# A change to a kernel

A Trainium2 kernel in Tile. Each change is traced through the code before it is run; then its result is given, and at the end why.

## The inputs

From the reference program:

~~~python
D_MODEL = 2048
BATCH = 1
SEQ = 256
DEPTH = 1
MEM_LEN = 256
RMS_EPS = 1e-6
MLSTM_HEADS = 4
MLSTM_WIDTH = D_MODEL // 2
MLSTM_V_DIM = MLSTM_WIDTH // MLSTM_HEADS
MLSTM_QK_DIM = MLSTM_V_DIM // 2
MLSTM_QK_WIDTH = MLSTM_HEADS * MLSTM_QK_DIM
MLSTM_CHUNK = 64
GATE_SOFTCAP = 15.0
RWKV_WIDTH = D_MODEL // 2
RWKV_HEAD = 64
RWKV_HEADS = RWKV_WIDTH // RWKV_HEAD
RWKV_DECAY_RANK = 64
RWKV_A_RANK = 64
RWKV_GATE_RANK = 160
RWKV_GN_EPS = 64e-5
MLSTM_COLS = (MLSTM_QK_WIDTH, MLSTM_QK_WIDTH, MLSTM_WIDTH, MLSTM_WIDTH, MLSTM_HEADS, MLSTM_HEADS)
RWKV_COLS = (RWKV_WIDTH, RWKV_WIDTH, RWKV_WIDTH, RWKV_DECAY_RANK, RWKV_A_RANK, RWKV_GATE_RANK)
MLSTM_TOTAL = sum(MLSTM_COLS)
RWKV_TOTAL = sum(RWKV_COLS)
GATE_TOTAL = 2 * D_MODEL
IN_COLS = MLSTM_TOTAL + RWKV_TOTAL + GATE_TOTAL
XATTN_HEADS = 4
XATTN_HEAD_DIM = 128
XATTN_WIDTH = XATTN_HEADS * XATTN_HEAD_DIM
D_FF = 4 * D_MODEL
CONV_WIDTH = 3
kernel_name = "hybrid_mlstm_rwkv7_gated_xattn_convffn"
~~~

The reference program's inputs, by name, type and shape:

~~~text
x: float32 [1, 256, 2048]
mem: float32 [1, 256, 2048]
mix_pre_norm: float32 [1, 2048]
w_in: float32 [1, 2048, 10536]
mlstm_b_i: float32 [1, 4]
mlstm_b_f: float32 [1, 4]
mlstm_head_norm: float32 [1, 1024]
rwkv_mu: float32 [1, 3360]
rwkv_w0: float32 [1, 1024]
rwkv_w_up: float32 [1, 64, 1024]
rwkv_a0: float32 [1, 1024]
rwkv_a_up: float32 [1, 64, 1024]
rwkv_g_up: float32 [1, 160, 1024]
rwkv_k_k: float32 [1, 1024]
rwkv_k_a: float32 [1, 1024]
rwkv_r_k: float32 [1, 16, 64]
rwkv_ln_g: float32 [1, 1024]
rwkv_ln_b: float32 [1, 1024]
w_branch_a: float32 [1, 1024, 2048]
w_branch_b: float32 [1, 1024, 2048]
w_mix_out: float32 [1, 2048, 2048]
mix_post_norm: float32 [1, 2048]
xattn_pre_norm: float32 [1, 2048]
mem_norm: float32 [1, 2048]
xattn_wq: float32 [1, 2048, 512]
xattn_wkv: float32 [1, 2048, 1024]
xattn_wo: float32 [1, 512, 2048]
xattn_post_norm: float32 [1, 2048]
ffn_pre_norm: float32 [1, 2048]
ffn_w_up: float32 [1, 2048, 16384]
ffn_conv_w: float32 [1, 3, 16384]
ffn_conv_b: float32 [1, 16384]
ffn_w_down: float32 [1, 8192, 2048]
ffn_post_norm: float32 [1, 2048]
~~~

## The kernel

This version passes the check below. Parts that the changes do not touch are left out, as marked.

~~~python
import math
from contextlib import ExitStack
import numpy as np
import concourse.bass as bass
import concourse.tile as tile
from concourse import mybir
F32 = mybir.dt.float32
F32R = mybir.dt.float32r
AF = mybir.ActivationFunctionType
ALU = mybir.AluOpType
AX = mybir.AxisListType
P = 128
D = 2048
S = 256
# ... lines 15 to 40 left out
        self.eng, self.fixed, self.per, self.spent = eng, fixed, per, 0.0
# ... lines 42 to 71 left out
    def add(self, gen, chain=0, phase=0, back=False, ahead_of=None, free=False):
# ... lines 73 to 96 left out
        for _ in range(n):
# ... lines 98 to 113 left out
def _layer(ctx, tc, nc, d, dbg):
# ... lines 115 to 118 left out
    wp = ctx.enter_context(tc.tile_pool(name="wp", bufs=4))
    mp = ctx.enter_context(tc.tile_pool(name="mp", bufs=1))
    pp = ctx.enter_context(tc.tile_pool(name="pp", bufs=4, space=bass.MemoryType.PSUM))
    def U(name, shape=None, dt=F32):
        return mp.tile(shape or [P, 8, S], dt, tag="U", bufs=7, name=name)
    def T2(name, shape=None, dt=F32):
        return mp.tile(shape or [P, 2, S], dt, tag="T2", bufs=6, name=name)
    def big(name, shape=None, dt=F32):
        return mp.tile(shape or [P, KD, S], dt, tag="big", bufs=2, name=name)
    def hT(name):
        return mp.tile([P, KD, S], F32R, tag="hT", bufs=2, name=name)
    def C(name, tag, shape=None, dt=F32):
        return mp.tile(shape or [P, S], dt, tag=tag, bufs=1, name=name)
    def small(name, shape, bufs=2):
        return mp.tile(shape, F32, tag="sm_" + name, bufs=bufs, name=name)
    def acc(name, shape=None):
        return pp.tile(shape or [P, 512], F32, tag="acc", bufs=4, name=name)
    def aux(name, shape=None):
        return pp.tile(shape or [P, 512], F32, tag="aux", bufs=4, name=name)
    def mm(out, lhsT, rhs, start=True, stop=True):
        pe.matmul(out, lhsT, rhs, start=start, stop=stop, skip_group_check=True)
    def keep_warm(n):
        q = aux("warm", [P, P])
        for _ in range(n):
# ... lines 143 to 151 left out
    def ccol(n, w, o=0):
        return con[:, CC[n] + o:CC[n] + o + w]
    ident = ccol("id", 128)
    E2 = [slice(0, 64), slice(64, 128)]
# ... lines 156 to 185 left out
    def bc(ap, n):
        return ap.unsqueeze(1).broadcast_to((ap.shape[0], n, ap.shape[1]))
# ... lines 188 to 263 left out
    def block(kind, srcs, xs, evac, before=None, cols=512, pool_=None, pre=None, bankwise=False, tail=0):
        blocks.append(dict(kind=kind, srcs=srcs, xs=xs, evac=evac, before=before, cols=cols,
                           pool=pool_ or acc, pre=pre, task=None, bankwise=bankwise, tail=tail))
# ... lines 267 to 269 left out
    class Feed:
        def __init__(self, order):
# ... lines 272 to 274 left out
            self.sm = [big(f"w0{i}", [P, 4, 2, 512]) for i in range(2)]
        def begin(self):
            r = self.raw[0] = self.sm[0][:, 0]
# ... lines 278 to 283 left out
        def dma(self, upto):
            while self.nd <= min(upto, len(self.src) - 1):
                s = self.src[self.nd]
                if self.nd < 8:
                    r = self.sm[self.nd // 4][:, self.nd % 4]
                else:
                    r = wp.tile(list(s.shape), F32, tag="raw", bufs=4, name="raw")
# ... lines 291 to 302 left out
        def hi(self, upto):
            while self.ns <= min(upto, len(self.src) - 1):
# ... lines 305 to 307 left out
                nc.scalar.copy(wh, r)
                self.st[self.ns] = [wh, None]
                self.ns += 1
        def first(self):
            r, wh, wl = self.raw.pop(0), self.staged("wh", self.src[0], 0), self.staged("wl", self.src[0], 0)
            nc.vector.tensor_copy(wh[:, 0], r[:, 0])
            for kj in range(2):
                x_split(0, kj)
                if kj:
                    nc.scalar.copy(wh[:, 1], r[:, 1])
# ... lines 318 to 320 left out
        def early(self, i):
            r = self.raw.pop(i)
            wh, wl = self.staged("wh", r, i), self.staged("wl", r, i)
            nc.vector.tensor_copy(wh, r)
            nc.vector.tensor_sub(wl, r, wh)
            self.st[i] = [wh, wl]
            self.ns, self.nl = i + 1, i + 1
# ... lines 328 to 350 left out
    def visits():
        out = []
        for b in blocks:
            n = len(b["srcs"])
            if b is xv:
                out.append((b, 0, 2))
            elif b is xq_:
                out += [(b, 0, n), (xv, 2, len(xv["srcs"]))]
            elif b is entry[0]:
                out += [(v, c, c + 1) for c in range(n) for v in entry]
            elif b is not entry[1]:
                out.append((b, 0, n))
        return out
    def run():
# ... lines 365 to 372 left out
        for b, c0, c1 in order:
            if c0 == 0:
# ... lines 375 to 380 left out
                for _ in range(n):
                    if b["pool"] is acc:
                        if len(ring) >= 4:
                            side.need(ring[-4]["task"])
                        ring.append(b)
                    o = b["pool"](b["kind"], [P, 2, S] if b["kind"] == "fm" or b is xv else None)
                    b["banks"].append(o[:, 0:b["cols"]] if b["cols"] < 512 else o)
                if b["bankwise"]:
                    b["apart"] = aux("fm", [P, S])
# ... lines 390 to 396 left out
            for ci, s in enumerate(srcs):
# ... lines 398 to 401 left out
                if twin and b is entry[0]:
                    feed.early(i + 2)
# ... lines 404 to 410 left out
                for kj in range(s.shape[1]):
                    xh, xl = b["xs"](k) if kj else ahead
                    first, last = k == 0, k == nk - 1
                    if b["kind"] == "fm":
                        steps = []
                        for m in range(nm):
                            o = banks[m // 2][:, m % 2]
                            a, c = wh[:, kj, m * P:(m + 1) * P], wl[:, kj, m * P:(m + 1) * P]
                            steps.append([(o, a, xh, first and m % 2 == 0, False), (o, c, xh, False, last),
# ... lines 420 to 425 left out
                        elif entry and b is entry[0] and k < 4:
                            steps = [[v[0] for v in steps], [v[1] for v in steps], [v[2] for v in steps]]
                        elif b is blocks[0] and k < 4:
# ... lines 429 to 434 left out
                    elif b is xv:
# ... lines 436 to 449 left out
            if nt:
# ... lines 451 to 453 left out
                for s in tail:
                    w = feed.st.pop(i)
                    for kj in range(s.shape[1]):
                        steps.append((w[0][:, kj], w[1][:, kj]) + tuple(ahead[len(steps)]))
# ... lines 458 to 492 left out
            if end:
                b["task"] = side.add(b["evac"](banks))
                if b is xq_ or b is xk:
                    side.need(b["task"])
                pend.append(b["task"])
# ... lines 498 to 528 left out
    M, tasks = {}, {}
    flip = [0]
    def PR():
        flip[0] += 1
        if flip[0] % 2:
            M["pr"] = C("pr", "bg1", [P, 2, 2, S])
        return M["pr"][:, 1 - flip[0] % 2]
    def shiftmix(out, pr, mi, rows=slice(0, P)):
        act.activation(out[rows], pr[rows], AF.Copy, scale=om[rows, mi:mi + 1])
        dve.scalar_tensor_tensor(out[rows, 1:S], pr[rows, 0:S - 1], pcol("mu", mi)[rows], out[rows, 1:S],
                                 op0=ALU.mult, op1=ALU.add)
    def statistic():
        dve.tensor_scalar(om, pcol("mu", 0, 27), -1.0, 1.0, op0=ALU.mult, op1=ALU.add)
        dve.tensor_scalar(oka, pcol("ka", 0, 8), -1.0, 1.0, op0=ALU.mult, op1=ALU.add)
# ... lines 543 to 545 left out
        yield from st0.finish(3)
    def sm_evac(ps):
        s1, s2 = T2("smw"), C("smr", "mt1", [P, 2, 96])
# ... lines 549 to 554 left out
        for _ in range(3):
            yield
        pr, p2 = aux("smT", [P, 2, S]), aux("smT", [P, S])
# ... lines 558 to 562 left out
        wa, gl = C("wa", "m0"), T2("gl")
# ... lines 564 to 568 left out
        R = [T2("rows") for _ in range(4)]
        M["rows"] = R
        tasks["gates"] = side.add(gates(), chain=1)
        act.copy(R[0][0:4, 0], p2[32:36])
        act.copy(R[0][0:4, 1], p2[64:68])
# ... lines 574 to 576 left out
    def sm_rest(wa, gl0, gl1):
        hid = [C("xw", "mt1", dt=F32R), C("xa", "mt0", dt=F32R)]
        uh, ul = U("uh", [P, 2, 1024], F32R), C("ul", "au0", [P, 1024], F32R)
        for i, h in enumerate(hid):
            act.copy(h[E2[i]], wa[E2[i]])
            dve.tensor_sub(h[E2[1 - i]], wa[E2[i]], h[E2[i]])
            act.copy(uh[E2[i], i], up[E2[i]])
            yield
            act.copy(uh[E2[1 - i], i], up[E2[i]])
            if i == 0:
                ud = C("ud", "au1", [P, 1024], F32R)
                nc.scalar.copy(ud, up)
                dve.spent += 1135.0
# ... lines 590 to 592 left out
        outs = [("lw", "w0"), ("at", "a0")]
        for name, bias in outs:
            M[name] = U(name)
        for _ in range(4):
            yield
        for p2 in range(4):
            qs = [aux("zwa", [P, 2, S]) for _ in range(2)]
            cs = [slice((p2 * 2 + j) * P, (p2 * 2 + j + 1) * P) for j in range(2)]
            for i in range(2):
                for j in range(2):
                    mm(qs[i][:, j], uh[:, i, cs[j]], hid[i], start=(j == 0), stop=False)
            for j in range(2):
                for i in range(2):
                    mm(qs[i][:, j], ul[E2[i], cs[j]], hid[i][E2[i]], start=False)
            for i, (name, bias) in enumerate(outs):
                for j in range(2):
                    p = p2 * 2 + j
                    act.activation(M[name][:, p], qs[i][:, j], AF.Sigmoid, bias=pcol(bias, p))
# ... lines 611 to 620 left out
    def gates():
        act.copy(id4, con[0:4, 0:4])
# ... lines 623 to 631 left out
        dve.tensor_scalar(R[0], R[0], CAP, None, op0=ALU.mult)
# ... lines 633 to 638 left out
        dve.scalar_tensor_tensor(R[4], R[4], -1.0, R[5], op0=ALU.mult, op1=ALU.add)
        yield
        dve.tensor_tensor_scan(R[5], seg[0:4], R[4], 0.0, op0=ALU.mult, op1=ALU.add)
        dve.tensor_scalar(R[2], seg[0:4], 1.0, 1e30, op0=ALU.subtract, op1=ALU.mult)
# ... lines 643 to 662 left out
        for dq in (1, 2, 3):
            for c in range(4):
                if c < dq:
                    dve.tensor_scalar(csr[dq][:, c], cl4[:, c], wsum[:, c, dq:dq + 1], None, op0=ALU.add)
                elif c < 2 * (dq // 2) + 2:
                    pool.tensor_copy(csr[dq][:, c], cl4[:, c])
            yield
        for _ in range(4):
            yield
        fl = lambda v: v.rearrange("p c t -> p (c t)")
        q8 = aux("gcol", [P, 8, 4])
# ... lines 674 to 679 left out
        pw = U("pw", [P, 4, 384])
        M["pw"] = pw
        g2 = T2("g2", dt=F32R)
        split(g2[0:4, 0], g2[0:4, 1], R[6])
        for _ in range(4):
            yield
        qs = [aux("gbc", [P, 2, S]) for _ in range(2)]
        for h2, q in enumerate(qs):
            for j in range(2):
                sel = id4[:, h2 * 2 + j:h2 * 2 + j + 1].broadcast_to((4, P))
                mm(q[:, j], sel, g2[0:4, 0], stop=False)
                mm(q[:, j], sel, g2[0:4, 1], start=False)
        for h2, q in enumerate(qs):
# ... lines 693 to 701 left out
        for o in (0, 256):
            for e in range(2):
                v = pw[E2[e], :, o + e * 64:o + e * 64 + 64]
                dve.tensor_mul(v, v, bc(ccol("im", 64)[E2[e]], 4))
            pool.memset(pw[E2[1], :, o:o + 64], 0.0)
        yield
    pce = cp.tile([P, 8, 4], F32, name="pce")
    def r_evac(hf):
        def gen(ps):
            if hf == 0:
                yield from statistic()
                M["rr"] = U("rr")
            for g in range(2):
                pr = PR()
                dve.tensor_mul(pr, ps[g], bc(st0.rb, 2))
                yield
                for j in range(2):
                    p = hf * 4 + g * 2 + j
                    shiftmix(M["rr"][:, p], pr[:, j], p)
                yield
        return gen
    def k_evac(hf):
        def gen(ps):
            if hf == 0:
                M["KR"] = big("KR", [P, 8, 4, 2, 64])
                M["BK"] = big("BK", [P, 8, 4, 2, 64])
            kr = M["BK"].rearrange("p a c s t -> p a (c s t)")
            for g in range(2):
                pr = PR()
                dve.tensor_mul(pr, ps[g], bc(st0.rb, 2))
# ... lines 732 to 741 left out
    def k_group(p0):
        yield from side.patience(tasks["smr"], 60)
        KR, BK, at, lw, rr = M["KR"], M["BK"], M["at"], M["lw"], M["rr"]
        ss = slice(p0, p0 + 2)
        yield from side.patience(tasks["gates"], 60)
        if p0 == 0:
            tables("natural_log_exp_and_others")
        if p0 % 4:
            kt = U("kt", [P, 4, 2, S])
            k2, kk, nr, ep = (kt[:, i] for i in range(4))
        else:
            kt = [C("kt", f"au{i}", [P, 2, 2, S]) for i in range(2)]
            k2, kk, nr, ep = (kt[i // 2][:, i % 2] for i in range(4))
        kr = BK.rearrange("p a c s t -> p a (c s t)")[:, ss, 0:S]
        f8 = lambda v: v.rearrange("p a (c t) -> p (a c) t", c=4)
        KR8, BK8 = (v[:, ss].rearrange("p a c s t -> p (a c) s t") for v in (KR, BK))
        cum = lw[:, ss]
        for j in range(2):
            dve.tensor_tensor_scan(cum[:, j], seg, cum[:, j], 0.0, op0=ALU.mult, op1=ALU.add)
# ... lines 761 to 763 left out
        q = yield from head_sums("ssk", nr)
# ... lines 765 to 770 left out
        for j in range(2):
            act.activation(k2[:, j], at[:, p0 + j], AF.Identity, scale=pcol("ka", p0 + j), bias=oka[:, p0 + j:p0 + j + 1])
        dve.tensor_mul(kk, kk, nr)
        dve.tensor_mul(KR8[:, :, 1], f8(rr[:, ss]), f8(ep))
        dve.scalar_tensor_tensor(KR8[:, :, 0, 1:64], f8(kk)[:, :, 1:64], -1.0, f8(ep)[:, :, 0:63],
                                 op0=ALU.mult, op1=ALU.mult)
        dve.tensor_scalar(KR8[:, :, 0, 0], f8(kk)[:, :, 0], -1.0, None, op0=ALU.mult)
        pool.tensor_copy(pce[:, ss], ep.rearrange("p a (c t) -> p a c t", c=4)[:, :, :, 63])
        dve.tensor_mul(k2, kr, k2)
        yield
        act.activation(nr, cum, AF.Exp, scale=-DECAY)
        dve.tensor_mul(kk, kk, at[:, ss])
        yield
        for e in range(2):
            dve.tensor_mul(BK8[E2[e], :, e], f8(kk)[E2[e]], f8(nr)[E2[e]])
            dve.tensor_mul(BK8[E2[e], :, 1 - e], f8(k2)[E2[e]], f8(nr)[E2[e]])
        yield
        for j in range(2):
            dve.scalar_tensor_tensor(rr[:, p0 + j], rr[:, p0 + j], pcol("rk", p0 + j), k2[:, j], op0=ALU.mult, op1=ALU.mult)
        yield
    def head_sums(name, v):
        h, l = T2("hsh", dt=F32R), T2("hsl", dt=F32R)
        yield
        split(h, l, v)
        for _ in range(4):
            yield
        q = aux(name, [P, 2, S])
        for j in range(2):
            mm(q[:, j], bones, h[:, j], stop=False)
            mm(q[:, j], bones, l[:, j], start=False)
        return q
    def inverses():
        yield from side.patience(tasks["k"], 60)
# ... lines 804 to 824 stand in the diff
                    for e in range(2):
                        mm(qs[hf][e][:, j], flat(BK[E2[e], hf * 4 + j, c]), flat(KR[E2[e], hf * 4 + j, c]))
            for hf in range(2):
                for e in range(2):
                    nc.scalar.copy(gr[hf][:, e], qs[hf][e][:, :, 64:128])
                    nc.vector.tensor_mul(ab[hf][:, e], qs[hf][e][:, :, 0:64], bc(sm, 4))
            if c == 0:
                yield
            for hf in range(2):
# ... lines 834 to 840 stand in the diff
                dve.spent += 900.0
                yield
# ... lines 843 to 864 stand in the diff
            dve.tensor_tensor(o, A[:, j + 1:32, j].unsqueeze(2).broadcast_to((P,) + n),
                              L[:, j, 0:j + 1].unsqueeze(1).broadcast_to((P,) + n), op=ALU.mult)
            dve.tensor_add(L[:, j + 1:32, 0:j + 1], L[:, j + 1:32, 0:j + 1], o)
            if j % 2:
                yield
        dve.spent += 1135.0
        yield
        nc.vector.transpose(flat(M["cmt"][:, 0]), L.rearrange("p c i -> p i c"))
        M["m0"] = C("m", "m0", [P, 2, 4, 32])
        for hf in range(2):
            nc.vector.tensor_copy(M["m0"][:, hf], M["cmt"][:, 0, :, hf * 4:hf * 4 + 4].rearrange("p s j -> p j s"))
        dve.transpose(flat(M["cmt"][:, 1]), flat(L))
        M["inv"] = True
        start_rwkv()
        yield
    def start_rwkv():
        if M.get("inv") and ("v", 0) in M and ("v", 1) in M and "r" not in tasks:
            tasks["r"] = side.add(rwkv(), chain=GAP, phase=5)
    def v_evac(hf):
        def gen(ps):
            if hf == 0:
                M["vT"], M["vt"] = U("vT"), U("vt", [P, 2, 1024])
            for g in range(2):
                p0 = hf * 4 + g * 2
                pr = PR()
                dve.tensor_mul(pr, ps[g], bc(st0.rb, 2))
# ... lines 891 to 894 left out
            for _ in range(4):
                yield
            qs = [aux("vt", [P, 4, 128]) for _ in range(2)]
            for t in range(2):
                for j in range(4):
                    pe.transpose(qs[t][:, j], M["vT"][:, hf * 4 + j, t * P:(t + 1) * P], ident)
            for t in range(2):
                act.copy(M["vt"][:, t, hf * 512:(hf + 1) * 512], qs[t])
# ... lines 903 to 905 left out
            tasks["bon", hf] = side.add(bonus(hf), back=True, ahead_of=tasks["inv"])
        return gen
    def bonus(hf):
        yield from side.patience(tasks["k"], 60)
        M["bv"] = M["vT"]
        for g in range(2):
            p0 = hf * 4 + g * 2
            q = yield from head_sums("bon", M["rr"][:, p0:p0 + 2])
            dve.tensor_mul(M["bv"][:, p0:p0 + 2], q, M["vT"][:, p0:p0 + 2])
            yield
    T = [cp.tile([P, 4, 64], F32, name=f"T{hf}") for hf in range(2)]
    GAP = 3
    def rwkv():
        KR, BK, vt, cmt = M["KR"], M["BK"], M["vt"], M["cmt"]
        sm, im = ccol("sm", 64), ccol("im", 64)
        flat = lambda ap: ap.rearrange("p a t -> p (a t)")
        bd = bc(ccol("bd", 64), 4).rearrange("p j (b s) -> p j b s", b=2)
        H = range(2)
        heads = [(hf, j, e) for hf in H for j in range(4) for e in H]
        bg = C("bg", "bg0", [P, 2, 512])
        bkt = [bg[:, hf].rearrange("p (j t) -> p j t", j=4) for hf in H]
        gr = M["gr"]
        ab, uv = M["ab"], [v[:, 1] for v in M["au"]]
        m0, m1 = M["m0"], C("m", "m1", [P, 2, 4, 32])
# ... lines 930 to 954 stand in the diff
        def inverse(c, hf, k):
            return cmt[:, k, :, c * 8 + hf * 4:c * 8 + hf * 4 + 4].rearrange("p s j -> p j s")
        def diagonal(c):
            for hf in H:
                dve.tensor_copy(m0[:, hf], inverse(c, hf, 0))
        def transposed(c):
            for hf in H:
                dve.tensor_mul(mt[hf].rearrange("p j (b s) -> p j b s", b=2),
                               inverse(c, hf, 1).unsqueeze(2).broadcast_to((P, 4, 2, 32)), bd)
        def values(c):
            for hf in H:
                v = vt[E2[c % 2], c // 2, hf * 512:(hf + 1) * 512].rearrange("p (j e v) -> p e j v", j=4, e=2)
                for e in H:
                    act.copy(uv[hf][E2[1 - e], e], v[:, e])
        def carried(c):
            for hf in H:
                for e in H:
                    act.copy(ab[c][hf][E2[e], e], KR[E2[e], hf * 4:hf * 4 + 4, c, 0])
                    act.copy(uv[hf][E2[e], e], T[hf][E2[e]])
        def quarter(name, c, js, more):
            q = aux(name, [P, 512])
            if more:
                turn(q[:, 256:512].rearrange("p (j t) -> p j t", j=2), c, 1, js)
            return q, q[:, 0:256].rearrange("p (h j s) -> p h j s", h=2, j=4)
        def level1(c, q, v, more):
            for hf, j, e in heads:
                mm(v[quart[1][e], hf, j], ab[c][hf][quart[0][e], e, j, 32:64], m0[quart[0][e], hf, j])
            def evac():
                act.copy(m1[quart[1][0]], v[quart[1][0]])
                dve.tensor_copy(m1[quart[1][1]], v[quart[1][1]])
                if more:
                    act.copy(flat(bkt[1][:, 0:2]), q[:, 256:512])
            return evac
        dve.spent += 350.0
        transposed(0)
        values(0)
        yield
        level1(0, *quarter("lv1", 0, (0, 1), True), True)()
# ... lines 993 to 999 stand in the diff
            for hf, j, e in heads:
                r = slice(0, P) if c else E2[1 - e]
# ... lines 1002 to 1008 stand in the diff
                for e in H:
                    r = quart[0][e]
                    dve.tensor_copy(mt[hf][r, :, 32:64], v[r, hf])
                    act.copy(uv[hf][E2[e], e], x[E2[e], hf])
            if more:
                act.copy(flat(bkt[1][:, 2:4]), q[:, 256:512])
            for f in ev:
                f()
            yield
            if more:
                diagonal(c + 1)
            yield
            if c == 2:
                yield from turned(0, ysb_done)
                yield
            q = aux("U", [P, 2, 4, 64])
            ev = []
# ... lines 1026 to 1032 stand in the diff
                act.copy(uv[hf][E2[0], 0], q[E2[0], hf])
                dve.tensor_copy(uv[hf][E2[1], 1], q[E2[1], hf])
            if more:
                act.copy(bkt[0], qb)
            for f in ev:
                f()
            yield
            if more:
                transposed(c + 1)
            yield
            if more:
                lv1 = quarter("lv1", c + 1, (0, 1), c + 1 < 3)
                q = aux("Tn", [P, 2, 4, 64])
                for hf, j, e in heads:
# ... lines 1047 to 1053 stand in the diff
            f = level1(c + 1, *lv1, c + 1 < 3) if more else None
            if more:
                for hf in H:
                    pcb = pce[:, hf * 4:hf * 4 + 4, c].unsqueeze(2).broadcast_to((P, 4, 64))
                    if c:
                        dve.tensor_add(T[hf], T[hf], q[:, hf])
                        dve.tensor_mul(T[hf], T[hf], pcb)
# ... lines 1061 to 1077 stand in the diff
                carried(c + 1)
            yield
            if c % 2:
                ysb_done = ysb
                yield from norm(ysb, [gr[hf][1].rearrange("p e j t -> p (e j) t") for hf in H])
        yield from turned(1, ysb)
        tasks["hb"] = side.add(hb_split(), back=True)
    def norm(ysb, sqs):
        for hf, y in enumerate(ysb):
            mean = small("gm", [P, 8])
            dve.tensor_reduce(mean, y, axis=AX.X, op=ALU.add)
            dve.tensor_scalar(mean, mean, -1.0 / 64, None, op0=ALU.mult)
            dve.tensor_add(y, y, mean.unsqueeze(2).broadcast_to((P, 8, 64)))
            act.activation(sqs[hf], y, AF.Square)
            yield
        rs = []
        for hf in range(2):
            var = small("gv", [P, 8])
            dve.tensor_reduce(var, sqs[hf], axis=AX.X, op=ALU.add)
            rs.append(small("gr", [P, 8]))
            rstd_of(rs[hf], var, 64, GN_EPS)
        yield
        for hf, y in enumerate(ysb):
            dve.tensor_mul(y, y, rs[hf].unsqueeze(2).broadcast_to((P, 8, 64)))
        yield
    def turned(tt, ysb):
        for hf in range(2):
            side.need(tasks["bon", hf])
        qs = [aux("yT", [P, 4, 128]) for _ in range(2)]
        for hf, y in enumerate(ysb):
            for j in range(4):
                pe.transpose(qs[hf][:, j], y[:, j * 2:j * 2 + 2].rearrange("p a b -> p (a b)"), ident)
        for hf in range(2):
            for j in range(4):
                p = hf * 4 + j
                o = M["bv"][:, p, tt * P:(tt + 1) * P]
                dve.scalar_tensor_tensor(o, qs[hf][:, j], pcol("lng", p), o, op0=ALU.mult, op1=ALU.add)
        yield
    def q_evac(i):
        def gen(ps):
            if i == 0:
                yield from side.patience(tasks["k"], 12)
                M["qk"] = U("qk")
            qk = M["qk"]
            for g in range(2):
                o = qk[:, i * 4 + g * 2:i * 4 + g * 2 + 2]
                if i == 0:
                    dve.tensor_mul(o, ps[g], bc(st0.rb, 2))
                else:
                    dve.scalar_tensor_tensor(o, ps[g], 128 ** -0.5, bc(st0.rb, 2), op0=ALU.mult, op1=ALU.mult)
                yield
            if i == 1:
                side.need(tasks["gates"])
                for h2 in range(2):
                    qs = [aux("sc", [P, 384]) for _ in range(2)]
                    for h in (h2 * 2, h2 * 2 + 1):
                        for jt in range(2):
                            mm(qs[h % 2][:, jt * 256:jt * 256 + 256 - jt * 128], qk[:, 4 + h, jt * 128:(jt + 1) * 128],
                               qk[:, h, jt * 128:256])
                    for h in (h2 * 2, h2 * 2 + 1):
                        dve.tensor_mul(M["pw"][:, h], M["pw"][:, h], qs[h % 2])
                    yield
        return gen
    def vm_evac(n):
        def gen(ps):
            if n == 0:
                M["vm"] = U("vm", [P, 2, 1024])
# ... lines 1145 to 1148 left out
    def o_evac(n):
        def gen(ps):
            if n == 0:
                side.need(tasks["bon", 1])
                M["so"] = U("so", [P, 2, 1024])
# ... lines 1154 to 1162 left out
    def mlstm():
        pw, vm, so = M["pw"], M["vm"], M["so"]
        M["pws"] = T2("pws")
        dve.tensor_add(M["pws"].rearrange("p a b -> p (a b)").rearrange("p (h q) -> p h q", h=4),
                        pw[:, :, 128:256], pw[:, :, 256:384])
        for t in range(2):
            js = [0] if t == 0 else [0, 1]
            qd = aux("den", [P, 4])
# ... lines 1171 to 1175 left out
            qn = [aux("num", [P, 2, 256]) for _ in range(2)]
# ... lines 1177 to 1186 left out
            for h in range(4):
                if h % 2 == 0:
                    jk = T2("jk")
# ... lines 1190 to 1194 left out
            for h in range(4):
                o = so[:, t, h * 256:(h + 1) * 256]
                dve.scalar_tensor_tensor(o, qn[h // 2][:, h % 2], r[:, h:h + 1], o, op0=ALU.mult, op1=ALU.mult)
            yield
        ha = [U(f"ha{i}", dt=F32R) for i in range(2)]
        M["ha"] = ha
        for k4 in range(2):
            qs = [aux("haT", [P, 2, S]) for _ in range(2)]
            for j in range(4):
                for t in range(2):
                    k = k4 * 4 + j
                    pe.transpose(qs[j // 2][:, j % 2, t * P:(t + 1) * P], so[:, t, k * P:(k + 1) * P], ident)
            for j in range(4):
                k = k4 * 4 + j
                split_gain(ha[0][:, k], ha[1][:, k], qs[j // 2][:, j % 2], pcol("hn", k))
            yield
    def hb_split():
        need_ha()
        gl0, gl1 = M["gl"]
        gup = [C("gup", f"au{i}", [P, 2, 512]) for i in range(2)]
# ... lines 1215 to 1217 left out
        hb = [U(f"hb{i}", dt=F32R) for i in range(2)]
        M["hb"] = hb
        gs, g3 = T2("gs", dt=F32R), C("g3", "m0", dt=F32R)
        split(gs[:, 0], gs[:, 1], gl0)
        act.copy(g3[0:32], gl1[0:32])
        dve.tensor_sub(g3[32:64], gl1[0:32], g3[0:32])
        act.copy(g3[64:96], gl1[0:32])
        yield
        yield
        for p2 in range(4):
            if p2 % 2 == 0:
                w = gup[p2 // 2]
                wh, wl = C("gwh", "bg0", [P, 2, 512], F32R), C("gwl", "bg1", [P, 512], F32R)
                split(wh[:, 0], wl, w[:, 0])
                act.copy(wh[0:32, 1], w[0:32, 1])
                dve.tensor_sub(wh[64:96, 1], w[0:32, 1], wh[0:32, 1])
                act.copy(wh[32:64, 1], w[0:32, 1])
                for _ in range(4):
                    yield
            s2 = slice(p2 * 2, p2 * 2 + 2)
            q = aux("zg", [P, 2, S])
# ... lines 1239 to 1244 left out
            for j in range(2):
                p = p2 * 2 + j
                dve.scalar_tensor_tensor(M["bv"][:, p], M["bv"][:, p], pcol("lnb", p), q[:, j], op0=ALU.add, op1=ALU.mult)
            split(hb[0][:, s2], hb[1][:, s2], M["bv"][:, s2])
            yield
    def gate_evac(i, cb):
        def gen(ps):
            sg = [T2("sg") for _ in range(2)]
            M["sg", i, cb] = sg
            for g in range(2):
                dve.tensor_mul(sg[g], ps[g], bc(st0.rb, 2))
# ... lines 1256 to 1258 left out
    def br_evac(i, cb):
        def gen(ps):
            sg = M["sg", i, cb]
            if cb == 0 and i == 0:
                M["pa"] = [U("pa0"), U("pa1")]
# ... lines 1264 to 1276 left out
    def y_evac(b, st, key, gname):
        def gen(ps):
            if b == 0:
                M[key] = [U("z0"), U("z1")]
# ... lines 1281 to 1289 left out
            if b == 3:
                yield from st.finish_row()
        return gen
    TH = [slice(0, P), slice(P, S)]
    def y_last(b, st, key, gname):
# ... lines 1295 to 1299 left out
        def gain():
            M["xg"] = T2("xg")
            act.activation(M["xg"][:, 0], M["xr"][0][:, 0], AF.Identity, scale=pcol("fg", 0))
        def mid(ps):
            M["sql"] = C("sql", "bg0", [P, 2, S])
# ... lines 1305 to 1321 left out
    class Residual:
        def __init__(self, st, key, st2, hi, lo, gname, early):
            self.a = (st, key, hi, lo, gname)
            self.early, self.stats = early, None
            self.st2, self.ready = st2, 0
            self.task = side.add(self.run(), chain=2 if early else 0)
        def run(self):
            st, key, hi, lo, gname = self.a
            z, xr = M[key], M["xr"]
            for _ in range(10):
# ... lines 1332 to 1337 left out
            if not self.early:
                keep_warm(5)
            def parts(i, js=(0, 1)):
# ... lines 1341 to 1343 left out
                for j in js:
                    k = i * 2 + j
                    dve.scalar_tensor_tensor(lo[:, k], part(xr, i)[:, j], pcol(gname, k), hi[:, k],
                                             op0=ALU.mult, op1=ALU.subtract)
                self.ready = i + 1
            def scale(i):
                dve.tensor_mul(part(z, i), part(z, i), bc(rb, 2))
            def add(i):
                dve.tensor_add(part(xr, i), part(xr, i), part(z, i))
            if self.early:
                yield
            a, x = part(z, 0), part(xr, 0)
            for j in range(2):
                if j == 0 and not self.early:
                    for t in TH:
                        dve.tensor_mul(a[:, 0, t], a[:, 0, t], rb[:, t])
                    for t in TH:
                        dve.scalar_tensor_tensor(hi[:, 0, t], a[:, 0, t], pcol(gname, 0), M["xg"][:, 0, t],
                                                 op0=ALU.mult, op1=ALU.add)
# ... lines 1363 to 1365 left out
                if j == 0 and not self.early:
                    dve.scalar_tensor_tensor(lo[:, 0], x[:, 0], pcol(gname, 0), hi[:, 0], op0=ALU.mult,
                                             op1=ALU.subtract)
            if self.early:
# ... lines 1370 to 1375 left out
            for i in range(1, 8):
# ... lines 1377 to 1382 left out
                if i == 1 and not self.early:
                    side.more()
                if self.early:
# ... lines 1386 to 1389 left out
                elif i == 6:
                    self.stats = side.add(self.squares(), chain=1)
                yield
        def squares(self):
# ... lines 1394 to 1396 left out
            for _ in range(2):
                yield
            yield from self.st2.finish_row()
        def wait(self, n):
            for _ in range(n):
# ... lines 1402 to 1406 left out
        def tile(self, k):
            n = min(k // 2 + (3 if self.early else 2), 8)
# ... lines 1409 to 1413 left out
    for hf in range(2):
        block("fm", W("w_in", 2 + hf), xs0, k_evac(hf))
    for hf in range(2):
# ... lines 1417 to 1431 left out
    def mem_prep():
        M["mh"], M["ml"] = hT("mh"), hT("ml")
        ts = []
        for c in range(10):
            if c % 2 == 0 and c < 8:
                ts.append(C("mem", f"bg{c // 2 % 2}", [P, 4, S]))
# ... lines 1438 to 1445 left out
        yield from stm.finish()
# ... lines 1447 to 1462 left out
    def load_x():
        M["xr"] = [U("xr0"), U("xr1")]
# ... lines 1465 to 1480 left out
    def kx_evac(ps):
        M["kT"] = [T2("kT") for _ in range(2)]
        for g in range(2):
            dve.tensor_mul(M["kT"][g], ps[g], bc(stm.rb, 2))
        yield
    def qx_evac(ps):
        M["qT"] = [T2("qT") for _ in range(2)]
        M["pl"] = U("pl", [P, 4, 2, S], F32R)
        for g in range(2):
            act.copy(M["qT"][g], ps[g])
        tasks["sm"] = side.add(stagger([softmax(h) for h in range(4)]), chain=1, free=True)
        yield
    def vx_half(ps, g):
        if g == 0:
            M["xv"] = C("xv", "bg0", [P, 2, 512], F32R)
            M["xvl"] = [C("xvl", f"gx{t}", [P, 512], F32R) for t in range(2)]
# ... lines 1497 to 1499 left out
        for t in range(2):
            nc.vector.scalar_tensor_tensor(M["xvl"][t][:, c], ps[g][:, t], stm.rc[:, t:t + 1], M["xv"][:, t, c],
                                           op0=ALU.mult, op1=ALU.subtract)
    def vx_evac(ps):
        yield
    def stagger(gens):
        live, left = [], list(gens)
        live.append(left.pop(0))
        next(live[0])
        yield
        yield from M["res"].wait(4)
        n = 1
        while live or left:
            if left and n % 2 == 0:
                live.append(left.pop(0))
            n += 1
            for g in list(live):
# ... lines 1517 to 1521 left out
    def softmax(h):
        qT, kT = M["qT"], M["kT"]
        q = aux("xsc", [P, 2, S])
# ... lines 1525 to 1530 left out
        if h == 0:
            yield from M["res"].wait(4)
            M["spr"] = C("spr", "bg1", [P, 2, 2, S])
            M["sx"] = small("sx", [P, 2, 2], bufs=1)
            for i, sc in enumerate((128 ** -0.5, -128 ** -0.5)):
                dve.tensor_scalar(M["sx"][:, i], stx.rc, sc, None, op0=ALU.mult)
# ... lines 1537 to 1543 left out
        for t in range(2):
            dve.tensor_scalar(pr[:, t], pr[:, t], ps_[:, t:t + 1], None, op0=ALU.mult)
        for _ in range(3):
            yield
        q = aux("xpT", [P, 2, S])
# ... lines 1549 to 1551 left out
        if h % 2 == 0:
            M["pTs", h // 2] = C("pT", f"au{h // 2}", [P, 2, 2, S], F32R)
        M["pT", h] = M["pTs", h // 2][:, h % 2]
        act.copy(M["pT", h], q)
        nc.vector.tensor_sub(M["pl"][:, h], q, M["pT", h])
        yield
    def xo():
        M["oT"] = U("oT", [P, 2, 4, S], F32R)
        for h2 in range(2):
            q = aux("xo", [P, 2, S])
# ... lines 1562 to 1577 left out
    def need_o():
        side.need(tasks["sm"])
# ... lines 1580 to 1582 left out
        xgain, after, mid, gen = y_last(b, st3, "z2", "xpostg")
# ... lines 1584 to 1587 left out
    def start_ffn():
        M["cv"] = C("cv", "ysb0", [P, 4, P])
# ... lines 1590 to 1593 left out
    def actile(k):
        while len(M["ac"]) <= (k // 16 if k < 32 else 2 + (k - 32) // 8):
            n = len(M["ac"])
            M["ac"].append(big("ac") if n < 2 else U("ac"))
        return M["ac"][k // 16][:, k % 16] if k < 32 else M["ac"][2 + (k - 32) // 8][:, (k - 32) % 8]
    def fu_evac(b):
        def gen(ps):
            us = [C("us", f"bg{g}", [P, 2, S]) for g in range(2)]
            tt = [[C("tg", f"m{j}") for j in range(2)], [C("tu", f"mt{j}") for j in range(2)]]
# ... lines 1603 to 1607 left out
            def taps(i):
                for j in range(2):
                    f = i * 64 + b * 2 + j
                    o, u = tt[i][j], us[i][:, j]
                    dve.scalar_tensor_tensor(o[:, 1:S], u[:, 0:S - 1], cv[:, 1, f:f + 1], o[:, 1:S],
                                             op0=ALU.mult, op1=ALU.add)
                    dve.scalar_tensor_tensor(o[:, 2:S], u[:, 0:S - 2], cv[:, 0, f:f + 1], o[:, 2:S],
                                             op0=ALU.mult, op1=ALU.add)
            if b == 0:
                yield from M["res"].wait(30)
# ... lines 1618 to 1839 left out
~~~

## The check

Each version is built for the chip and then run in the instruction-level simulator with its race detector on. The run must end, and the outputs must be finite and agree with the reference within bounds. A version can fail by a data race, a semaphore race, a deadlock, NaN or inf, wrong values, a read of memory that it has not written, or a refusal by the build. The simulator fills memory that was never written with NaN and refuses most reads of bytes that still belong to an earlier tile. Tile gives a tile its slot at its first write; tiles of one tag take their slots in the order in which the code first writes them, while other ready work may be reordered; a deadlock over slots is found when the kernel is built.

## Change 1, to the kernel above

~~~diff
--- before.py
+++ after.py
@@ -804,21 +804,25 @@
         KR, BK = M["KR"], M["BK"]
         flat = lambda v: v.rearrange("p a b -> p (a b)")
         sm = ccol("sm", 64)
-        comp = C("comp", "bg0", [P, 32, 32])
+        M["cmt"] = U("cmt", [P, 2, 32, 32])
+        comp = M["cmt"][:, 1]
         at = comp.rearrange("p t u -> p u t")
         odd = C("bg", "bg1", [P, 2, 512])
         gx = [C("gx", f"gx{hf}", [P, 512]) for hf in range(2)]
         M["gr"] = [[v.rearrange("p (e j t) -> p e j t", e=2, j=4) for v in (gx[hf], odd[:, hf])] for hf in range(2)]
         M["au"] = [C("au", f"au{hf}", [P, 2, 2, 4, 64]) for hf in range(2)]
-        late = [v[:, 0] for v in M["au"]]
-        M["ab"] = [[T2("ab", [P, 2, 4, 64]) for _ in range(2)] for _ in range(2)] + [late, late]
-        M["cmt"] = U("cmt", [P, 2, 32, 32])
+        M["ab"] = [[T2("ab", [P, 2, 4, 64]) for _ in range(2)] for _ in range(2)] + [[v[:, 0] for v in M["au"]]]
+        M["ysb"] = [C(f"ysb{hf}", f"ysb{hf}", [P, 8, 64]) for hf in range(2)]
         def gram(c):
-            ab = M["ab"][c]
-            gr = [M["gr"][hf][c % 2] for hf in range(2)]
             if c == 2:
                 M["gr2"] = U("gr2", [P, 2, 1024])
-                gr = [M["gr2"][:, 0, hf * 512:hf * 512 + 512].rearrange("p (e j t) -> p e j t", e=2, j=4) for hf in range(2)]
+                g2, a3 = [[M["gr2"][:, k, hf * 512:hf * 512 + 512].rearrange("p (e j t) -> p e j t", e=2, j=4) for hf in range(2)] for k in range(2)]
+                M["ab"].append(a3)
+                for hf in range(2):
+                    M["gr"][hf].append(g2[hf])
+                    M["gr"][hf].append(M["ysb"][hf].rearrange("p (e j) t -> p e j t", e=2))
+            ab = M["ab"][c]
+            gr = [M["gr"][hf][c] for hf in range(2)]
             qs = [[aux("gram", [P, 4, 128]) for _ in range(2)] for _ in range(2)]
             for hf in range(2):
                 for j in range(4):
@@ -834,7 +838,7 @@
                 for e in range(2):
                     for b in range(2):
                         r = slice(e * 64 + b * 32, e * 64 + b * 32 + 32)
-                        pool.tensor_copy(at[r, c * 8 + hf * 4:c * 8 + hf * 4 + 4], ab[hf][r, e, :, b * 32:b * 32 + 32])
+                        (nc.vector if c == 3 else pool).tensor_copy(at[r, c * 8 + hf * 4:c * 8 + hf * 4 + 4], ab[hf][r, e, :, b * 32:b * 32 + 32])
             yield
         def paced(gen):
             for _ in gen:
@@ -843,22 +847,14 @@
         yield from paced(gram(0))
         yield from paced(gram(1))
         yield from paced(gram(2))
-        L = M["gr2"][:, 1].rearrange("p (c i) -> p c i", c=32)
+        yield from paced(gram(3))
+        L = C("L", "bg0", [P, 32, 32])
         pool.memset(L, 0.0)
         pool.memset(flat(L)[:, 0:1024:33], 1.0)
-        q = aux("gramA", [P, 8, 64])
-        for p in range(8):
-            for e in range(2):
-                mm(q[E2[e], p], BK[E2[e], p, 3, e], KR[E2[e], p, 3, 0])
-        o = at[:, 24:32]
-        nc.vector.tensor_scalar(o, q[:, :, 0:32], ccol("bd", 1), None, op0=ALU.mult)
-        nc.vector.scalar_tensor_tensor(o, q[:, :, 32:64], ccol("bd", 1, 32), o, op0=ALU.mult, op1=ALU.add)
-        dve.spent += 672.5
-        yield
         A = M["cmt"][:, 0]
         dve.transpose(flat(A), flat(comp))
         yield
-        tmp = C("tmp", "bg0", [P, 1024])
+        tmp = flat(M["cmt"][:, 1])
         for j in range(31):
             n = 31 - j, j + 1
             o = tmp[:, 0:n[0] * n[1]].rearrange("p (r i) -> p r i", r=n[0])
@@ -930,25 +926,18 @@
         quart = [[slice(e * 64 + b * 32, e * 64 + b * 32 + 32) for e in H] for b in H]
         mt = [C("mt", f"mt{hf}", [P, 4, 64]) for hf in H]
         ysb = [None, None]
-        def gram(c, hf):
-            qs = [aux("gram", [P, 4, 128]) for _ in H]
-            for j in range(4):
-                for e in H:
-                    mm(qs[e][:, j], flat(BK[E2[e], hf * 4 + j, c]), flat(KR[E2[e], hf * 4 + j, c]))
-            def evac():
-                for e in H:
-                    dve.tensor_mul(ab[c][hf][:, e], qs[e][:, :, 0:64], bc(sm, 4))
-                    dve.tensor_mul(gr[hf][c % 2][:, e], qs[e][:, :, 64:128], bc(im, 4))
-            return evac
-        def early(c):
+        def masked(c, to):
             def mask():
                 for hf in H:
-                    v = gr[hf][c].rearrange("p e j t -> p (e j) t")
-                    nc.vector.tensor_mul(v, v, bc(im, 8))
+                    nc.vector.tensor_mul(to[hf].rearrange("p e j t -> p (e j) t"),
+                                         gr[hf][c].rearrange("p e j t -> p (e j) t"), bc(im, 8))
+                    gr[hf][c] = to[hf]
                 dve.spent += 1345.0
             return mask
         def booked():
             dve.spent += 1345.0
+        own = lambda c: masked(c, [gr[hf][c] for hf in H])
+        masks = [(own(0), own(1)), (own(2), booked), (booked, booked)]
         def turn(q, c, hf, js):
             for j in js:
                 pe.transpose(q[:, j - js[0]], flat(BK[:, hf * 4 + j, c]), ident)
@@ -993,7 +982,9 @@
         yield
         for c in range(4):
             more = c < 3
-            if c % 2 == 0:
+            if c == 0:
+                ysb = M["ysb"]
+            elif c == 2:
                 ysb = [C(f"ysb{hf}", f"ysb{hf}", [P, 8, 64]) for hf in H]
             q, v = quarter("lv2", c, (2, 3), more)
             x = aux("X", [P, 2, 4, 64])
@@ -1002,7 +993,7 @@
                 mm(x[E2[e], hf, j], ab[c][hf][r, e, j], uv[hf][r, e, j])
             ev = []
             if more:
-                ev.append(gram(c + 1, 0) if c == 2 else booked if c else early(0))
+                ev.append(masks[c][0])
             for hf, j, e in heads:
                 mm(v[quart[0][e], hf, j], m1[quart[1][e], hf, j], mt[hf][quart[1][e], j, 32:64])
             for hf in H:
@@ -1026,7 +1017,7 @@
             if more:
                 qb = aux("bkt", [P, 4, 128])
                 turn(qb, c, 0, (0, 1, 2, 3))
-                ev.append(gram(c + 1, 1) if c == 2 else booked if c else early(1))
+                ev.append(masks[c][1])
             for hf, j, e in heads:
                 mm(q[E2[e], hf, j], mt[hf][E2[e], j], uv[hf][E2[e], e, j])
             for hf in H:
@@ -1047,7 +1038,7 @@
                     mm(q[E2[e], hf, j], bkt[hf][:, j, e * 64:e * 64 + 64], uv[hf][:, e, j])
             qy = aux("Y", [P, 2, 4, 64])
             for hf, j, e in heads:
-                mm(qy[E2[e], hf, j], gr[hf][c % 2][:, e, j], uv[hf][:, e, j], start=(hf == 0 and j == 0), stop=(c == 0))
+                mm(qy[E2[e], hf, j], gr[hf][c][:, e, j], uv[hf][:, e, j], start=(hf == 0 and j == 0), stop=(c == 0))
             if c:
                 for hf, j, e in heads:
                     mm(qy[E2[e], hf, j], KR[E2[e], hf * 4 + j, c, 1], T[hf][E2[e], j], start=False)
@@ -1061,17 +1052,20 @@
                     else:
                         dve.tensor_mul(T[hf], q[:, hf], pcb)
             cr = E2[c % 2]
-            for hf in H:
-                ye = ysb[hf].rearrange("p (a b) v -> p b a v", b=2)
-                for e in H:
-                    act.copy(ye[cr, e], qy[E2[e], hf])
-            if c == 0:
+            def out():
                 for hf in H:
-                    nc.vector.tensor_mul(gr[hf][0].rearrange("p e j t -> p (e j) t"),
-                                         M["gr2"][:, 0, hf * 512:hf * 512 + 512].rearrange("p (a t) -> p a t", a=8), bc(im, 8))
+                    ye = ysb[hf].rearrange("p (a b) v -> p b a v", b=2)
+                    for e in H:
+                        act.copy(ye[cr, e], qy[E2[e], hf])
+            if c:
+                out()
+            else:
+                masked(3, [gr[hf][0] for hf in H])()
             if f:
                 f()
             yield
+            if c == 0:
+                out()
             if more:
                 values(c + 1)
                 yield
~~~

### Trace

1. Hunks in order.
 - (a) `inverses` head: `comp` moves from tag `bg0` to `M["cmt"][:, 1]` (tag U). `ab` gets three entries, `M["ysb"]` is made early, and `gram(2)` appends `gr` entries 2 and 3 and `ab` entry 3.
 - (b) The copies into `at` use `nc.vector` for c == 3.
 - (c) `gram(3)` replaces the `gramA` PSUM tile, `L` moves from `gr2[:, 1]` to `bg0`, and `tmp` moves from `bg0` to `cmt[:, 1]`.
 - (d) In `rwkv`, `gram` and `early` give way to `masked`, `own` and `masks`.
 - (e) `ysb` at c == 0 is `M["ysb"]`.
 - (f, g) The `ev` entries come from `masks[c]`.
 - (h) The Y matmul reads `gr[hf][c]`.
 - (i) `masked(3, ...)` runs at c == 0, and `out()` is delayed past a yield there.

2. List lengths. At the start `M["gr"][hf]` is `(gx[hf], odd[:, hf])`, built as a list of two, and `M["ab"]` has three entries: two T2 pairs, then `[v[:, 0] for v in M["au"]]`. Could `gram(2)` index too early? The `if c == 2` body runs before `ab = M["ab"][c]` and `gr = [M["gr"][hf][c] ...]`. After it, `ab` has 4 entries and each `gr[hf]` has 4. `gram(0)` and `gram(1)` use 0 and 1, and `gram(3)` uses 3. All exist.

3. Shapes. `gr2` is [P,2,1024]. `g2` is `[:,0,hf*512:+512]` and `a3` is `[:,1,...]`, each viewed [P,2,4,64]. `M["ysb"][hf]` is [P,8,64], viewed `p (e j) t -> p e j t`, [P,2,4,64]. The evacuation writes `[:, e]`, [P,4,64], from `qs[hf][e][:, :, 64:128]`, the same shape. Each bank holds 4×128 fp32 = 2 KiB, and four aux tiles are used, as in the first three grams.

4. `comp` coverage. `at` is the transposed view of `cmt[:,1]`. For c, hf, e, b the copies write rows `e*64+b*32..+32` and `u` from c*8+hf*4, four at a time. Over c = 0..3 that is u = 0..31, all 128 rows and t = 0..31, so the transpose reads only written bytes. For c = 3 the source `a3` was written in both e halves by `nc.vector.tensor_mul(ab[hf][:, e], ...)`. VectorE reads SBUF and writes SBUF here on the same 32-row quadrant, one input, which is legal. Values: the old code picked diagonal blocks with the `bd` columns and left the triangle unmasked; the new one takes `sm`-masked blocks as chunks 0 to 2 always did. The substitution reads only `A[:, j + 1:32, j]`. Equivalent by the chunk 0 to 2 path.

5. Reuse inside `cmt`. `dve.transpose(flat(A), flat(comp))` reads half 1 and writes half 0, so the operands do not overlap. `tmp` then overwrites half 1, after `comp` has had its last reader. For j = 0, tmp takes 31 elements; j = 15 takes 15·... in fact n = (16, 16), 256 elements; j = 30 takes 31. All are below 1024. `tmp` is written before each `tensor_add` reads it. Afterwards `nc.vector.transpose(flat(M["cmt"][:, 0]), L...)` replaces A, dead by then, and the second transpose replaces `tmp` from `flat(L)`. Tile tracks these accesses. `L` is fully set by `pool.memset(L, 0.0)`; the next `bg0` tenant printed on this path is `bg` in `rwkv`, written after L's last transposes. bg0 holds one slot of at least 4 KiB (`comp` was [P,32,32]), enough for L.

6. Masks by chunk in `rwkv`.
 - c = 0: `masks[0]` is `own(0)`, `own(1)`. Both `ev` lists run before the Y matmul reads `gr[hf][0]`.
 - After that matmul, `masked(3, [gr[hf][0] ...])()` writes gx from the raw ysb tile and rebinds `gr[hf][3]` to gx.
 - c = 1: `own(2)` masks `gr2[:,0]`; Y reads `odd`, masked earlier.
 - c = 2: Y reads `gr2[:,0]`; only `booked` runs.
 - c = 3: Y reads gx, masked once. `more` is false, so `masks[3]` is never indexed.

 Each of the four is masked exactly once. `norm` squares into `gr[hf][1]`, which is `odd`, after chunk 1's Y and again after chunk 3, so it never hits gx.

7. Does `out()` at c = 0 destroy raw chunk 3? The raw values sit in ysb. `masked(3, ...)()` stands before the `yield`, and `if c == 0: out()` after it. VectorE reads and ScalarE writes are different engines, but Tile orders the write after the read on the same tile. The gx write likewise follows PE's read of `gr[hf][0]`. `out` closes over `qy`, `ysb` and `cr`, which are not rebound until c = 1. `qy` keeps an aux slot through one yield; its reader needs no slot of PSUM, so it can proceed while another aux tile waits. `out()` at c = 0 writes rows 0:64 and c = 1 writes 64:128, so `norm` sees full tiles without leftover chunk-3 data.

8. `ab[3]` now lives in `gr2[:,1]`, so `level1(3)` at the end of chunk 2 reads it ready. `carried(3)` overwrites `[E2[e], e]` after those reads in code, and Tile holds the ScalarE copy behind PE's matmuls. `ab[2]` is `au[:,0]`, disjoint from `uv = v[:, 1]`.

9. Chunk 2's `ysb` allocation: `C(f"ysb{hf}", ...)` is first written by `out()` at c = 2, after `turned(0, ysb_done)` has read the old pair. One slot suffices.

10. Slots of U, 7 at 8 KiB. `cmt` is first written in `gram(0)` rather than after `gr2`, and `gr2` now lives into chunk 3. Is there a cycle? With `rr, pw, cmt, gr2, vT, vt, qk` live the count is 7. `vm` needs one freed: `qk` goes after the score matmuls or `rr` after `bonus`, neither behind `rwkv`. `so` has `side.need(tasks["bon", 1])`, freeing `rr`. Then pw, cmt, gr2, vT, vt, vm, so is 7. `ha` takes the slots of `pw` and `vm`. `pa1` would be an eighth beside `cmt, gr2, vT, vt, ha, ha, pa0`, so it can wait for `rwkv` to free one of them. No printed `rwkv` line reads `pa`, so that wait does not loop by itself. After `rwkv`, `vT, ha, ha, pa, pa, hb, hb` is 7. The lines giving block order and other ysb users are left out, so a residual slot risk remains.

11. Removed items: the `gramA` matmuls and the in-`rwkv` gram matmuls take their aux tiles with them; no explicit semaphore existed. Changes to `dve.spent` and yields alter pacing.

12. Weighing: no printed line gives a wrong value, an unwritten read or an illegal operand. The riskiest new access is chunk 3's raw gram parked in ysb; it is closed by `masked(3, ...)()` standing before the delayed `out()`. The longer life of `gr2` is the remaining risk, as a slot deadlock. The forecast is a pass.

Verdict before the run: it passes the check (chance of passing: 77 in 100).

### Result

The version passed the check.

## Why change 1 passed

A near version deadlocked:

~~~text
DeadlockException: Deadlock detected!
Tile so_3466 (needed by I-3467, InstActivation from kernel.py::51) is waiting for a slot of tag 'U' of pool 'mp' (bufs=7); all of that tag's slots are held by cmt_2982, gr2_3097, pw_1141, rr_547, vT_1880, vm_2949, vt_1881.
Tile raw_3499 (needed by I-3500, InstDMACopy from kernel.py::291) is waiting for a slot of tag 'raw' (without tag= or offset=, a tile's tag is its name) of pool 'wp' (bufs=4); all of that tag's slots are held by raw_3402, raw_3424, raw_3446, raw_3473.
If the tiles on a line above must be live at the same time, raise bufs= for their tag or give some of them another tag.
  line 1817, in kernel: with tile.TileContext(nc) as tc:
~~~

From that version to this one:

~~~diff
--- before.py
+++ after.py
@@ -805,22 +805,22 @@
         flat = lambda v: v.rearrange("p a b -> p (a b)")
         sm = ccol("sm", 64)
-        comp = C("comp", "bg0", [P, 32, 32])
+        M["cmt"] = U("cmt", [P, 2, 32, 32])
+        comp = M["cmt"][:, 1]
         at = comp.rearrange("p t u -> p u t")
         odd = C("bg", "bg1", [P, 2, 512])
         gx = [C("gx", f"gx{hf}", [P, 512]) for hf in range(2)]
-        spare = M["rr"].rearrange("p (a f) s -> p a (f s)", f=2)
         M["gr"] = [[v.rearrange("p (e j t) -> p e j t", e=2, j=4) for v in (gx[hf], odd[:, hf])] for hf in range(2)]
         M["au"] = [C("au", f"au{hf}", [P, 2, 2, 4, 64]) for hf in range(2)]
-        late = [v[:, 0] for v in M["au"]], [spare[:, hf].rearrange("p (e j t) -> p e j t", e=2, j=4) for hf in range(2)]
-        M["ab"] = [[T2("ab", [P, 2, 4, 64]) for _ in range(2)] for _ in range(2)] + list(late)
-        M["cmt"] = U("cmt", [P, 2, 32, 32])
+        M["ab"] = [[T2("ab", [P, 2, 4, 64]) for _ in range(2)] for _ in range(2)] + [[v[:, 0] for v in M["au"]]]
+        M["ysb"] = [C(f"ysb{hf}", f"ysb{hf}", [P, 8, 64]) for hf in range(2)]
         def gram(c):
-            ab = M["ab"][c]
             if c == 2:
                 M["gr2"] = U("gr2", [P, 2, 1024])
-            if c > 1:
+                g2, a3 = [[M["gr2"][:, k, hf * 512:hf * 512 + 512].rearrange("p (e j t) -> p e j t", e=2, j=4) for hf in range(2)] for k in range(2)]
+                M["ab"].append(a3)
                 for hf in range(2):
-                    v = M["gr2"][:, 0, hf * 512:hf * 512 + 512] if c == 2 else spare[:, 2 + hf]
-                    M["gr"][hf].append(v.rearrange("p (e j t) -> p e j t", e=2, j=4))
+                    M["gr"][hf].append(g2[hf])
+                    M["gr"][hf].append(M["ysb"][hf].rearrange("p (e j) t -> p e j t", e=2))
+            ab = M["ab"][c]
             gr = [M["gr"][hf][c] for hf in range(2)]
             qs = [[aux("gram", [P, 4, 128]) for _ in range(2)] for _ in range(2)]
@@ -848,12 +848,12 @@
         yield from paced(gram(1))
         yield from paced(gram(2))
-        L = M["gr2"][:, 1].rearrange("p (c i) -> p c i", c=32)
+        yield from paced(gram(3))
+        L = C("L", "bg0", [P, 32, 32])
         pool.memset(L, 0.0)
         pool.memset(flat(L)[:, 0:1024:33], 1.0)
-        yield from paced(gram(3))
         A = M["cmt"][:, 0]
         dve.transpose(flat(A), flat(comp))
         yield
-        tmp = C("tmp", "bg0", [P, 1024])
+        tmp = flat(M["cmt"][:, 1])
         for j in range(31):
             n = 31 - j, j + 1
@@ -927,12 +927,16 @@
         mt = [C("mt", f"mt{hf}", [P, 4, 64]) for hf in H]
         ysb = [None, None]
-        def unmask(c, hs):
+        def masked(c, to):
             def mask():
-                for hf in hs:
-                    v = gr[hf][c].rearrange("p e j t -> p (e j) t")
-                    nc.vector.tensor_mul(v, v, bc(im, 8))
+                for hf in H:
+                    nc.vector.tensor_mul(to[hf].rearrange("p e j t -> p (e j) t"),
+                                         gr[hf][c].rearrange("p e j t -> p (e j) t"), bc(im, 8))
+                    gr[hf][c] = to[hf]
                 dve.spent += 1345.0
             return mask
-        masks = [(unmask(0, H), unmask(1, H)), (unmask(2, (0,)), unmask(2, (1,))), (unmask(3, (0,)), unmask(3, (1,)))]
+        def booked():
+            dve.spent += 1345.0
+        own = lambda c: masked(c, [gr[hf][c] for hf in H])
+        masks = [(own(0), own(1)), (own(2), booked), (booked, booked)]
         def turn(q, c, hf, js):
             for j in js:
@@ -979,5 +983,7 @@
         for c in range(4):
             more = c < 3
-            if c % 2 == 0:
+            if c == 0:
+                ysb = M["ysb"]
+            elif c == 2:
                 ysb = [C(f"ysb{hf}", f"ysb{hf}", [P, 8, 64]) for hf in H]
             q, v = quarter("lv2", c, (2, 3), more)
@@ -1047,11 +1053,18 @@
                         dve.tensor_mul(T[hf], q[:, hf], pcb)
             cr = E2[c % 2]
-            for hf in H:
-                ye = ysb[hf].rearrange("p (a b) v -> p b a v", b=2)
-                for e in H:
-                    act.copy(ye[cr, e], qy[E2[e], hf])
+            def out():
+                for hf in H:
+                    ye = ysb[hf].rearrange("p (a b) v -> p b a v", b=2)
+                    for e in H:
+                        act.copy(ye[cr, e], qy[E2[e], hf])
+            if c:
+                out()
+            else:
+                masked(3, [gr[hf][0] for hf in H])()
             if f:
                 f()
             yield
+            if c == 0:
+                out()
             if more:
                 values(c + 1)
~~~

The place most likely to break is the U tag with its 7 slots. Chunk 3's gram results are now kept from `inverses` until late in `rwkv`, so any U tile holding them stays live that long. Here `a3` is the half `gr2[:, 1]`, freed because `L` moved to `bg0`; chunk 2's half keeps `gr2` live up to chunk 2's Y matmul anyway, and `a3` extends that only into chunk 3. The raw `gr` waits in `M["ysb"]`, on another tag, until `masked(3, [gr[hf][0] for hf in H])()` moves it to `gx` before the delayed `out()`. `rr` therefore has `bonus` as its last printed reader, and `o_evac` runs `side.need(tasks["bon", 1])` before creating `so`.

The near version put both in `spare = M["rr"].rearrange(...)`. Its `rr` then had readers in `rwkv` up to chunk 3, so that `side.need` no longer freed the slot. The message agrees: `so_3466` waits for U while `rr_547` is among the 7 holders, beside `cmt`, `gr2`, `pw`, `vT`, `vm` and `vt`. How the cycle closes is likely, not named: `rwkv` needs ScalarE work placed after I-3467, or matmuls behind the stalled block. The `raw_3499` line is likely downstream.

The deciding rule is that a slot frees only after its tile's last access; it comes from Tile's release rule and the message.

On a chip. No chip run of this version is shown, and a pass in the simulator leaves that open.

The trace in hindsight. The forecast was right. Step 10 decided it: it counted the 7 U tiles and found that `so` follows `side.need(tasks["bon", 1])`, which frees `rr`. The near run shows the same set with `rr` kept. Step 7 closed the order in ysb.



Step 10's argument for `pa1`, that no printed `rwkv` line reads it, is too weak: none reads `so` either, yet the near version deadlocked. Step 7's claim that the reader of `qy` can proceed was a guess resting on scheduler code left out. The pass settles both doubts for this build, and the other ysb users too.

To carry over. When a change parks data in a tile of a full tag, list that tile's new last reader and check that the next tile of the tag does not wait for a slot whose release stands behind work that tile itself holds up.
